# A change to a kernel

A Trainium2 kernel in Tile. Each change is traced through the code before it is run; then its result is given, and at the end why.

## The inputs

From the reference program:

~~~python
D_MODEL = 1024
BATCH = 1
SEQ = 512
DEPTH = 2
GRID_W = 64
CTX_LEN = 256
N_Q_HEADS = 8
N_KV_HEADS = 2
HEAD_DIM = 64
ATTN_WIDTH = N_Q_HEADS * HEAD_DIM
KV_WIDTH = N_KV_HEADS * HEAD_DIM
Q_BLOCK = 128
ROPE_THETA = 10000.0
POOL_WINDOWS = (2, 4, 8, 16)
N_POOL_GROUPS = 4
POOL_GROUP_DIM = 128
POOL_WIDTH = N_POOL_GROUPS * POOL_GROUP_DIM
MIX_IN_WIDTH = ATTN_WIDTH + 2 * KV_WIDTH + POOL_WIDTH
MIX_OUT_WIDTH = ATTN_WIDTH + POOL_WIDTH
CONV_WIDTH = D_MODEL
CONV_K = 3
N_EXPERTS = 16
EXPERT_FF = 1024
CAPACITY_FACTOR = 2
NORM_EPS = 1e-6
DEEPNORM_ALPHA = (2 * DEPTH) ** 0.25
DEEPNORM_BETA = (8 * DEPTH) ** -0.25
kernel_name = 'hybrid_flow_trunk_gqa_pool_shortconv_ecmoe'
_drawn_inputs = setup_inputs
def setup_inputs(seed: int = 0) -> dict:
    key = jax.random.key(seed)
    ks = jax.random.split(key, 24)
    f32 = jnp.float32
    n_even = (DEPTH + 1) // 2
    n_odd = DEPTH // 2
    def dense(k, shape, fan_in, mult=1.0):
        return jax.random.normal(k, shape, f32) * (mult * fan_in ** -0.5)
    def gain(k, shape):
        return 1.0 + 0.02 * jax.random.normal(k, shape, f32)
    def small(k, shape):
        return 0.02 * jax.random.normal(k, shape, f32)
    return {
        'x': jax.random.normal(ks[0], (BATCH, SEQ, D_MODEL), f32),
        'c': jax.random.normal(ks[1], (BATCH, D_MODEL), f32),
        'ctx': jax.random.normal(ks[2], (BATCH, CTX_LEN, D_MODEL), f32),
        'c_ctx': jax.random.normal(ks[3], (D_MODEL,), f32),
        'w_mod': dense(ks[4], (DEPTH, D_MODEL, 6 * D_MODEL), D_MODEL, 0.5),
        'b_mod': 0.01 * jax.random.normal(ks[5], (DEPTH, 6 * D_MODEL), f32),
        'ln_mix_g': gain(ks[6], (DEPTH, D_MODEL)),
        'ln_mix_b': small(ks[7], (DEPTH, D_MODEL)),
        'ln_ffn_g': gain(ks[8], (DEPTH, D_MODEL)),
        'ln_ffn_b': small(ks[9], (DEPTH, D_MODEL)),
        'w_mix_in': dense(ks[10], (n_even, D_MODEL, MIX_IN_WIDTH), D_MODEL),
        'q_norm_g': gain(ks[11], (n_even, HEAD_DIM)),
        'k_norm_g': gain(ks[12], (n_even, HEAD_DIM)),
        'w_pool_grp': dense(ks[13], (n_even, N_POOL_GROUPS, POOL_GROUP_DIM, POOL_GROUP_DIM), POOL_GROUP_DIM),
        'pool_scale': gain(ks[14], (n_even, POOL_WIDTH)),
        'w_mix_out': dense(ks[15], (n_even, MIX_OUT_WIDTH, D_MODEL), MIX_OUT_WIDTH, DEEPNORM_BETA),
        'w_conv_in': dense(ks[16], (n_odd, D_MODEL, 3 * CONV_WIDTH), D_MODEL),
        'conv_w': dense(ks[17], (n_odd, CONV_K, CONV_WIDTH), CONV_K),
        'w_conv_out': dense(ks[18], (n_odd, CONV_WIDTH, D_MODEL), CONV_WIDTH, DEEPNORM_BETA),
        'w_router': dense(ks[19], (DEPTH, D_MODEL, N_EXPERTS), D_MODEL),
        'w_exp_gate': dense(ks[20], (DEPTH, N_EXPERTS, D_MODEL, EXPERT_FF), D_MODEL),
        'w_exp_up': dense(ks[21], (DEPTH, N_EXPERTS, D_MODEL, EXPERT_FF), D_MODEL),
        'w_exp_down': dense(ks[22], (DEPTH, N_EXPERTS, EXPERT_FF, D_MODEL), EXPERT_FF, DEEPNORM_BETA),
    }
def setup_inputs(seed=0):
    import zlib
    import numpy as np
    out = dict(_drawn_inputs(seed))
    spreads = {}
    factors = {'ctx': 8.0,
     'c_ctx': 7.531,
     'b_mod': 8.0,
     'q_norm_g': 8.0,
     'k_norm_g': 8.0,
     'pool_scale': 8.0}
    for name, (base, spread) in spreads.items():
        noise = np.random.default_rng([zlib.crc32(name.encode()), seed]).standard_normal(out[name].shape)
        drawn = base * np.exp(spread * noise) if base else spread * noise
        out[name] = __import__('jax').numpy.asarray(drawn.astype(out[name].dtype))
    for name, factor in factors.items():
        out[name] = (out[name] * factor).astype(out[name].dtype)
    return out
~~~

## The kernel

This version passes the check below. Parts that the changes do not touch are left out, as marked.

~~~python
from contextlib import ExitStack
import numpy as np
import concourse.bass as bass
import concourse.tile as tile
from concourse import mybir
F32 = mybir.dt.float32
F32R = mybir.dt.float32r
BF16 = mybir.dt.bfloat16
AF = mybir.ActivationFunctionType
ALU = mybir.AluOpType
AX = mybir.AxisListType
PSUM = bass.MemoryType.PSUM
P = 128
D = 1024
KO = D // P
S = 512
TT = S // P
C = 256
NH = 8
NKV = 2
HD = 64
KH = KO // 2
KEYS = S + C
KT = KEYS // P
NE = 16
CAP = 64
EPS = 1e-6
ALPHA = (2 * 2) ** 0.25
WIN = (2, 4, 8, 16)
NEG = -1.0
PAD = 8
PW = S + 2 * PAD
_C = {}
# ... lines 34 to 40 stand in the diff
NCONST = _const_layout()
def _const_array():
    a = np.zeros((P, NCONST), np.float32)
    def put(name, v):
        o, n = _C[name]
        a[:, o:o + n] = np.asarray(v, np.float32).reshape(P, n)
    put("ident", np.eye(P))
    put("tri", np.triu(np.ones((P, P))))
    t = np.arange(S)
    row = (t // 64).astype(np.float32)
    col = (t % 64).astype(np.float32)
    inv = (np.float32(10000.0) ** (-np.arange(0, 32, 2, dtype=np.float32) / np.float32(32))).astype(np.float32)
    ang = np.concatenate([row[:, None] * inv, col[:, None] * inv], -1).astype(np.float32)
    cos, sin = np.cos(ang).astype(np.float32), np.sin(ang).astype(np.float32)
    put("cos", np.concatenate([cos, cos], -1).reshape(TT, P, HD).transpose(1, 0, 2))
# ... lines 56 to 65 stand in the diff
    iv = np.ones((4, 16))
    for g, w in enumerate(WIN):
        for i in range(w // 2):
            iv[g, i] = 1.0 / (i + w // 2)
        for i in range(w // 2 - 1):
            iv[g, 8 + i] = 1.0 / (w - 1 - i)
    put("inv", np.broadcast_to(iv, (P, 4, 16)))
    return a
_V = {}
# ... lines 75 to 81 stand in the diff
NVEC = _vec_layout()
def _cols(v):
    v = np.asarray(v)
    return np.moveaxis(v.reshape(v.shape[:-1] + (KO, P)), -1, 0)
def _pk(w):
# ... lines 87 to 89 left out
def _side(w):
    return np.stack([_pk(v) for v in np.split(np.asarray(w), 2, 1)])
def _half(w):
    return np.ascontiguousarray(_pk(w).reshape(P, 2, KO // 2, -1).transpose(1, 0, 2, 3))
def _pack(inp):
    g = {k: np.asarray(v) for k, v in inp.items()}
    o = {}
    o["cst"] = _const_array()
    vec = np.empty((P, NVEC), np.float32)
    def put(name, v):
        a, n = _V[name]
        vec[:, a:a + n] = v.reshape(P, n)
    put("cond", np.stack([_cols(g["c"][0]), _cols(g["c_ctx"])], -1))
    put("bcol", _cols(g["b_mod"].reshape(2, 6, D)))
    put("lng", _cols(np.stack([g["ln_mix_g"][0], g["ln_ffn_g"][0], g["ln_mix_g"][1]])))
    put("lnb", _cols(np.stack([g["ln_mix_b"][0], g["ln_ffn_b"][0], g["ln_mix_b"][1]])))
# ... lines 106 to 111 stand in the diff
    o["x"] = np.ascontiguousarray(g["x"][0].reshape(TT, P, D).transpose(1, 0, 2))
    w = g["w_mod"].reshape(2, KO, P, 6, 4, 256)
    ss = np.stack([w[:, :, :, [0, 1]], w[:, :, :, [3, 4]]], 1)
    ss = ss.transpose(0, 1, 5, 3, 2, 4, 6).reshape(2, 2, 4, P, KO, 512)
    gt = g["w_mod"].reshape(2, KO, P, 6, 2, 512)[:, :, :, [2, 5]].transpose(0, 3, 4, 2, 1, 5)
    o["wmod"] = np.concatenate([ss[:, 0], gt[:, 0], ss[:, 1], gt[:, 1]], 1)
    o["bmod"] = np.ascontiguousarray(g["b_mod"])
    perm = np.concatenate([np.arange(0, HD, 2), np.arange(1, HD, 2)])
    w = g["w_mix_in"][0]
    qk = (np.arange(NH + NKV)[:, None] * HD + perm[None]).reshape(-1)
    o["wqkv"] = _half(np.concatenate([w[:, qk], w[:, 640:768]], 1))
# ... lines 123 to 126 left out
    ci = g["w_conv_in"][0].reshape(KO, P, 3, KO, P)
# ... lines 128 to 133 left out
class Trunk:
    def __init__(self, nc, tc, ins, out, ctx):
        self.nc, self.tc, self.ins, self.out, self.ctx = nc, tc, ins, out, ctx
# ... lines 137 to 143 left out
    def cv(self, name, rows=P):
        o, n = _C[name]
        return self.cst[:rows, o:o + n]
    def vv(self, name):
        o, n = _V[name]
        return self.vec[:, o:o + n]
    def block(self, b, dt=F32, n=4096):
        self.n += 1
        return self.base.tile([P, n], dt, tag=f"B{b}" if isinstance(b, int) else b, name=f"blk{b}_{self.n}")
    def load(self, b, src, n):
        t = self.block(b)
        self.nc.sync.dma_start(t[:, :n], src)
        return t
    def next_load(self, b):
        it = self.queue.pop(0) if self.queue else None
        if it:
            name, src, n = it
            self.w[name] = (self.load(b, src, n), b)
        else:
            self.freed.append(b)
    def rows(self):
        return self.base.tile([P, 512], F32, name="rows", tag="rows")
    def split(self, hi, lo, src, eng=None):
        nc = self.nc
        nc.scalar.copy(hi, src)
        (eng or nc.vector).tensor_tensor(lo, src, hi.bitcast(F32), ALU.subtract)
    def mm3(self, out, ah, al, bh, bl, start, stop):
        mm = self.nc.tensor.matmul
        mm(out, ah, bh, start=start, stop=False)
        mm(out, ah, bl, start=False, stop=False)
        mm(out, al, bh, start=False, stop=stop)
    def rsqrt(self, r, v, pool):
        nc = self.nc
        n = list(v.shape)
        t = pool.tile(n, F32, name="rs_t", tag="rs_t", bufs=2)
        nc.scalar.activation(t, v, AF.Ln)
        nc.scalar.activation(r, t, AF.Exp, scale=-0.5)
        self.newton(r, v, t)
    def newton(self, r, v, t):
        nc = self.nc
        if v.shape[1] == 1:
            nc.vector.scalar_tensor_tensor(t, r, v, r, ALU.mult, ALU.mult)
        else:
            nc.vector.tensor_tensor(t, r, r, ALU.mult)
            nc.vector.tensor_tensor(t, t, v, ALU.mult)
        nc.vector.tensor_scalar(t, t, -0.5, 1.5, ALU.mult, ALU.add)
        nc.vector.tensor_tensor(r, r, t, ALU.mult)
# ... lines 191 to 195 left out
    def ln_finish(self, lt, n_out, y, pool, on_act=False):
        nc = self.nc
        st, mv, s = lt
# ... lines 199 to 206 left out
    def ln_rows(self, layer, ffn, pool, scale=True):
# ... lines 208 to 216 left out
    def residual(self, tt, gb):
# ... lines 218 to 220 left out
        nc.gpsimd.tensor_tensor(a, a, gb[1], ALU.add)
    def bank(self, tag="sc", shape=(P, 512), name="p"):
        return self.ps.tile(list(shape), F32, tag=tag, name=f"{name}_{tag}", bufs=4 if tag == "sc" else 1)
    def mod_a(self, W, R, rows):
        nc = self.nc
        W = W.rearrange("p (k n) -> p k n", k=KO)
        for k in range(KO):
            c = 32 * (k % 4)
            nc.tensor.matmul(R[c:c + 32, :], self.condp[:, k, :], W[:, k], start=k < 4, stop=k >= 4)
        nc.scalar.copy(rows, R)
# ... lines 231 to 237 stand in the diff
        for s in range(dst.shape[1]):
            nc.vector.tensor_tensor(dst[:, s, :, 2 * j:2 * j + 2], p4[:, s], bias, ALU.add)
    def mod_item(self, layer, i, misc):
        nc = self.nc
        name = f"m{layer}_{i}"
        st = {}
        def first():
            W, b = self.w[name]
            st["rows"] = self.rows()
            self.mod_a(W, misc("mod_R"), st["rows"])
            self.next_load(b)
        def second():
            rows = st["rows"]
            g, j = divmod(i, 6)
            if j < 4:
                m = self.mlat[:, g]
                self.mod_cols(layer, g, j, rows, misc("mod_pc"), m[:, None])
                if j == 3:
                    self.fold(self.FG if g else self.NG, m, 2 * layer if g else 1)
                return
            hf = j - 4
            p_b = misc("mod_b")
            if g == 0:
                nc.tensor.matmul(p_b, self.cv("selb"), rows, start=True, stop=True)
                sl = self.m2b[:, hf * 512:(hf + 1) * 512]
                nc.vector.tensor_tensor(sl, p_b, sl, ALU.add)
            else:
                r = slice(64 * hf, 64 * hf + 64)
                nc.tensor.matmul(p_b[r, :], self.cv("selb")[:, 0:64], rows, start=True, stop=True)
                nc.vector.tensor_tensor(self.m5b[r, :], p_b[r, :], self.m5b[r, :], ALU.add)
        return first, second
# ... lines 269 to 276 left out
    def fold(self, GB, m, ln):
        nc = self.nc
        g = self.vv("lng")[:, ln * KO:(ln + 1) * KO]
        b = self.vv("lnb")[:, ln * KO:(ln + 1) * KO]
        nc.vector.tensor_scalar(m[:, 1], m[:, 1], 1.0, None, ALU.add)
        nc.vector.tensor_tensor(GB[:, 0], g, m[:, 1], ALU.mult)
        nc.vector.tensor_tensor(GB[:, 1], b, m[:, 1], ALU.mult)
        nc.vector.tensor_tensor(GB[:, 1], GB[:, 1], m[:, 0], ALU.add)
    def run(self):
        nc, tc, ctx, ins = self.nc, self.tc, self.ctx, self.ins
        self.base = base = ctx.enter_context(tc.tile_pool(name="base", bufs=1))
# ... lines 288 to 294 stand in the diff
        self.FG = base.tile([P, 2, KO], F32, name="FG")
        self.NG = base.tile([P, 2, KO], F32, name="NG")
        self.m5b = base.tile([P, 512], F32, name="m5b")
        self.slotT = base.tile([P, TT, NE], F32, name="slotT")
        self.gateT = base.tile([P, TT, NE], F32, name="gateT")
        self.smc = base.tile([P, 4], F32, name="smc")
        self.slotb = base.tile([NE, S], BF16, name="slotb")
        nc.gpsimd.memset(self.condp, 0.0)
        nc.scalar.activation(self.condp[:, :, 0:2], self.vv("cond").rearrange("p (k s) -> p k s", s=2), AF.Silu)
        nc.scalar.preload_act_table_set("natural_log_exp_and_others")
        def item(name, ap):
            pat = {3: "p a b -> p (a b)", 4: "p a b c -> p (a b c)"}[len(ap.shape)]
            return name, ap.rearrange(pat), int(np.prod(ap.shape[1:]))
        def experts(l):
            return [item(f"{n}{l}_{e}_{h}", ins["w" + n][l, e, h])
                    for e in range(NE) for n in ("g", "u", "d") for h in range(2)]
        ci = [item(f"ci{f}", ins["wci"][f]) for f in range(KO)]
        m = [[item(f"m{l}_{i}", ins["wmod"][l, i]) for i in range(12)] for l in range(2)]
# ... lines 313 to 319 stand in the diff
        self.moe(0)
        self.layer1_mixer()
        self.moe(1)
    def layer0_mixer(self):
        nc, tc, ins, base = self.nc, self.tc, self.ins, self.base
# ... lines 325 to 378 stand in the diff
                    return rows
                def mod0_cols(p, rows):
                    self.mod_cols(0, 0, p, rows, misc("mod_pc"), mc)
# ... lines 382 to 388 stand in the diff
                                                ALU.mult, ALU.add)
                        self.split(hi, lo, xx[:, k])
                def mm_q(k):
                    for t in range(TT):
                        sl = slice(t * P, (t + 1) * P)
                        self.mm3(psq[t], uH[:, k, sl], uL[:, k, sl], wr[:, k % 2, 0, 0:512], wr[:, k % 2, 1, 0:512],
                                 k == 0, k == KO - 1)
                def mm_kv(k):
                    for t in (4, 5, 0, 1, 2, 3):
                        hi, lo = (uH[:, k], uL[:, k]) if t < TT else (uc[:, k, 0], uc[:, k, 1])
                        sl = slice((t % TT) * P, (t % TT + 1) * P)
                        self.mm3(pskv[t // 2][:, t % 2], hi[:, sl], lo[:, sl], wr[:, k % 2, 0, 512:768],
# ... lines 401 to 407 stand in the diff
                    mm_q(2 * p)
                    mm_kv(2 * p)
                    prep(2 * p + 1)
                    if p < 3:
# ... lines 412 to 590 stand in the diff
                while size < w:
                    nxt = bufs[0]
                    bufs.reverse()
                    lo = 2 * size - 1
                    nc.gpsimd.tensor_tensor(nxt[:, lo:PW], cur[:, lo:PW], cur[:, lo - size:PW - size], ALU.add)
                    cur = nxt
                    size *= 2
                src = cur[:, PAD + w // 2 - 1:PAD + w // 2 - 1 + S]
                pin = pp[:, g, PAD:PAD + S]
                nc.vector.scalar_tensor_tensor(pd, src, 1.0 / w, pin, ALU.mult, ALU.subtract)
# ... lines 601 to 605 left out
            def pool_mm(g):
                pg = misc("p_g")
# ... lines 608 to 611 left out
            def norm(i, osb):
# ... lines 613 to 616 left out
                def fin():
                    p_r = misc("p_r")
# ... lines 619 to 622 left out
                    self.split(apH[:, i], apL[:, i], osb)
                return fin
            def pv(i, kt, p_o, pts):
                kv = i // 2
# ... lines 627 to 658 stand in the diff
                        nc.scalar.activation(pt, p_t, AF.Exp)
# ... lines 660 to 686 stand in the diff
        Y = H if layer == 0 else self.A
        wr = self.vv("wr").rearrange("p (l k e) -> p l k e", l=2, k=KO)[:, layer]
        misc = lambda name: self.bank(name=name)
        p_ls = [self.bank(q, (P, NE), "p_l") for q in "gu"]
        p_a = self.bank("d", (NE, S), "p_a")
        steps = [s for l, i in mods for s in self.mod_item(l, i, misc)]
        tail = [s for l, i in tail for s in self.mod_item(l, i, misc)]
        tmp = [sp[:, i * 512:i * 512 + 512] for i in range(2)]
        us = [sp[:, (2 + i) * 512:(3 + i) * 512].rearrange("p (k n) -> p k n", k=KH) for i in range(3)]
        work = sp[:NE, 5 * 512:6 * 512]
# ... lines 697 to 701 left out
        st = wk.tile([P, TT, 4, 6], F32, name="o_st")
        mvs = wk.tile([P, TT, 2], F32, name="o_mv")
        rr = wk.tile([P, TT, 3], F32, name="o_r")
# ... lines 705 to 708 left out
        def consts():
            pc = misc("p_cc")[:, 0:2 * NE].rearrange("p (a e) -> p a e", a=2)
# ... lines 711 to 716 left out
        def project(t, n0, n1):
            sl = slice(t * P, (t + 1) * P)
            p_y = self.bank(name="p_y")[:, 0:n1 - n0]
            o = 512 * (n0 // 512)
            for k in range(KO):
                wh, wl = (v[:, n0 - o:n1 - o] for v in w[n0 // 512][k])
# ... lines 723 to 829 left out
    def topk(self, layer, aff, work, steps):
        nc, tc = self.nc, self.tc
        ident = self.cv("ident")
        with tc.tile_pool(name=f"tk{layer}", bufs=1) as wk:
# ... lines 834 to 863 left out
    def moe(self, layer):
        nc, tc, ins = self.nc, self.tc, self.ins
        last = layer == 1
        H = self.H
        if layer == 0:
            self.A = self.base.tile([P, TT, D], F32, tag="A", name="A")
        A = self.A
        with tc.tile_pool(name=f"ex{layer}", bufs=2) as wk:
# ... lines 872 to 913 left out
                st = wk.tile([P, S], F32R, name="st")
                nc.vector.tensor_scalar(st, pb, self.cv("slot1"), None, ALU.is_equal)
# ... lines 916 to 1030 left out
        sl = slice(b * 256, b * 256 + 256)
        u = wk.tile([P, 2, 256], F32, name="u1t", tag="sel")
        pt = self.bank(shape=(P, 2, 256), name="p_tr")
# ... lines 1034 to 1053 left out
        raw = self.w[f"ci{f}"][0][:, :3072].rearrange("p (b k c) -> p b k c", b=3, k=KO)[:, (1, 2, 0)[b]]
# ... lines 1055 to 1058 left out
        nc, tc, ins, base = self.nc, self.tc, self.ins, self.base
        uH, uL = self.u1
        with tc.tile_pool(name="l1", bufs=1) as pool:
# ... lines 1062 to 1064 left out
            hx = base.tile([P, TT, D], F32, tag="H", name="H")
# ... lines 1066 to 1134 left out
    ins = {k: nc.dram_tensor(k, v.shape, mybir.dt.from_np(v.dtype), kind="ExternalInput").ap()
           for k, v in arrays.items()}
# ... lines 1137 to 1143 left out
~~~

## The check

Each version is built for the chip and then run in the instruction-level simulator with its race detector on. The run must end, and the outputs must be finite and agree with the reference within bounds. A version can fail by a data race, a semaphore race, a deadlock, NaN or inf, wrong values, a read of memory that it has not written, or a refusal by the build. The simulator fills memory that was never written with NaN and refuses most reads of bytes that still belong to an earlier tile. Tile gives a tile its slot at its first write; tiles of one tag take their slots in the order in which the code first writes them, while other ready work may be reordered; a deadlock over slots is found when the kernel is built. The race detector takes semaphore waits and drains, with what follows from them, as order. Queue order serves between TensorE's matmuls and transposes, except in the row-tile case below; on another engine it does not order a compute instruction's write after an earlier compute instruction's read, whatever the distance. It also counts as data races, when nothing orders them, two engines on one PSUM bank and 32-partition quadrant, reads included; two matmuls from different row tiles of one tiling mode into one bank and quadrant; and two Pool instructions in which different Q7 cores both read or both write the same 16 partitions, the cores being counted from each operand's start partition. A wait on an engine's compute instruction covers its earlier compute instructions. Most reads of SBUF or PSUM bytes last written under another tensor's name are refused, padding included.

## Change 1, to the kernel above

~~~diff
--- before.py
+++ after.py
@@ -34,7 +34,7 @@
 def _const_layout():
     off = 0
     for name, n in (("ident", P), ("tri", P), ("cos", TT * HD), ("sin", TT * HD), ("iota", CAP),
-                    ("slot1", 1), ("sel2", 2), ("selb", P), ("inv", 4 * 16)):
+                    ("slot1", 1), ("selb", P), ("inv", 4 * 16)):
         _C[name] = (off, n)
         off += n
     return off
@@ -56,10 +56,6 @@
     put("sin", np.concatenate([-sin, sin], -1).reshape(TT, P, HD).transpose(1, 0, 2))
     put("iota", np.broadcast_to(np.arange(1, CAP + 1), (P, CAP)))
     put("slot1", (np.arange(P) % CAP) + 1)
-    s2 = np.zeros((P, 2))
-    s2[0::32, 0] = 1
-    s2[1::32, 1] = 1
-    put("sel2", s2)
     sb = np.zeros((P, P))
     sb[0::32] = 1
     put("selb", sb)
@@ -75,7 +71,7 @@
 def _vec_layout():
     off = 0
     for name, n in (("cond", KO * 2), ("bcol", 2 * 6 * KO), ("lng", 3 * KO), ("lnb", 3 * KO),
-                    ("pscale", 4), ("convw", 3 * KO), ("wr", 2 * KO * NE)):
+                    ("pscale", 4), ("convw", 3 * KO), ("wr", 2 * KO * NE), ("sel2", 2)):
         _V[name] = (off, n)
         off += n
     return off
@@ -106,6 +102,10 @@
     put("pscale", g["pool_scale"][0].reshape(4, P).T)
     put("convw", np.moveaxis(_cols(g["conv_w"][0]), 1, 2))
     put("wr", np.stack([_pk(g["w_router"][l]) for l in range(2)], 1))
+    s2 = np.zeros((P, 2), np.float32)
+    s2[0::32, 0] = 1
+    s2[1::32, 1] = 1
+    put("sel2", s2)
     o["vec"] = vec
     o["xl"] = _pk(g["x"][0].T)
     o["xctx"] = _pk(g["ctx"][0].T)
@@ -231,7 +231,7 @@
     def mod_cols(self, layer, g, j, rows, pc, dst):
         nc = self.nc
         for b in range(4):
-            nc.tensor.matmul(pc[:, 2 * b:2 * b + 2], rows[:, b * P:(b + 1) * P], self.cv("sel2"),
+            nc.tensor.matmul(pc[:, 2 * b:2 * b + 2], rows[:, b * P:(b + 1) * P], self.vv("sel2"),
                              start=True, stop=True)
         bias = self.vv("bcol").rearrange("p (l i k) -> p l i k", l=2, i=6)[:, layer, 3 * g:3 * g + 2, 2 * j:2 * j + 2]
         p4 = pc[:, 0:8].rearrange("p (t k s) -> p s t k", t=2, k=2)
@@ -288,7 +288,6 @@
         self.cst = base.tile([P, NCONST], F32, name="cst")
         self.vec = base.tile([P, NVEC], F32, name="vec")
         nc.sync.dma_start(self.vec, ins["vec"])
-        nc.sync.dma_start(self.cst, ins["cst"])
         self.condp = base.tile([P, KO, 32], F32, name="condp")
         self.identb = base.tile([NE, NE], BF16, name="identb")
         self.mlat = base.tile([P, 2, 2, KO], F32, name="mlat")
@@ -313,7 +312,7 @@
         wco = [item(f"wco{h}", ins["wco"][h]) for h in range(2)]
         self.item, self.mitems = item, m
         self.w, self.freed = {}, []
-        self.queue = (m[0][4:] + m[1][:1] + [None] + m[1][1:4] + experts(0) + ci[:4] + [None] * 4
+        self.queue = (m[0][4:] + [None] * 2 + m[1][:4] + experts(0) + ci[:4] + [None] * 4
                       + m[1][4:6] + [ci[4]] + m[1][6:8] + ci[5:7] + m[1][8:10] + [ci[7]] + wco + m[1][10:]
                       + experts(1))
         self.layer0_mixer()
@@ -325,54 +324,68 @@
         ident = self.cv("ident")
         with ExitStack() as st:
             pool = st.enter_context(tc.tile_pool(name="l0", bufs=1))
+            ps = st.enter_context(tc.tile_pool(name="l0ps", bufs=1, space=PSUM))
+            bk = lambda tag, name, n=512, bufs=1: ps.tile([P, n], F32, tag=tag, name=name, bufs=bufs)
+            misc = lambda name: bk("misc", name)
             wgrp = pool.tile([P, 4, P], F32, name="wgrp")
             identr = pool.tile([P, P], F32R, name="identr")
             ones = pool.tile([P, 1], F32, name="ones")
+            zero = pool.tile([P, 1], F32, name="zero")
             mc = pool.tile([P, 2, 2, KO], F32, name="mc")
             kH = pool.tile([P, NKV, KEYS], F32R, name="kH")
             kL = pool.tile([66, NKV, KEYS], F32R, name="kL")
             v = pool.tile([P, KT, NKV * HD], F32, name="v")
+            ms = [pool.tile([P, TT, P], F32R, name=f"ms{i}") for i in range(2)]
+            junk = pool.tile([P, KEYS], BF16, name="junk")
+            nmx = pool.tile([P, NH, TT], F32, name="nmx")
+            sm = pool.tile([P, NH, TT], F32, name="sm")
+            ri = pool.tile([P, NH, TT], F32, name="ri")
             with ExitStack() as s2:
                 qp = s2.enter_context(tc.tile_pool(name="l0q", bufs=1))
                 gq = qp.tile([P, 2 * HD], F32, name="gq")
+                khl = qp.tile([P, 2 * KT, P], F32R, name="khl")
+                ssk, rk, tk = (qp.tile([P, 2 * KT], F32, name=f"k_{i}") for i in range(3))
+                ssq, rq, tq = (qp.tile([P, TT, NH], F32, name=f"q_{i}") for i in range(3))
                 nc.gpsimd.dma_start(gq, ins["qkg"].broadcast_to([P, 2 * HD]))
                 nc.gpsimd.dma_start(wgrp, ins["wgrp"])
                 nc.gpsimd.memset(ones, 1.0)
+                nc.gpsimd.memset(zero, 0.0)
                 mi = self.mitems[0]
                 ld = lambda b, it: self.load(b, it[1], it[2])
-                xl = ld(4, self.item("", ins["xl"]))
-                xk = ld(5, self.item("", ins["xctx"]))
-                ps = s2.enter_context(tc.tile_pool(name="l0ps", bufs=1, space=PSUM))
-                psq = [ps.tile([P, 512], F32, name=f"psq{t}") for t in range(TT)]
-                pskv = [ps.tile([P, 2, 256], F32, name=f"pskv{t}") for t in range(3)]
-                misc = lambda name: ps.tile([P, 512], F32, tag="misc", name=name)
-                wq = [None, None]
+                xl, xk = self.block(4), self.block(5)
+                wq = [self.block(1), None]
+                xl3 = xl.rearrange("p (k n) -> p k n", k=KO)
+                xk3 = xk[:, :KO * C].rearrange("p (k n) -> p k n", k=KO)
+                wq3 = lambda h: wq[h][:, :KH * 768].rearrange("p (k n) -> p k n", k=KH)
+                def load_pair(p):
+                    k = slice(2 * p, 2 * p + 2)
+                    if p == 2:
+                        wq[1] = self.block(2)
+                    kk = slice(2 * p % KH, 2 * p % KH + 2)
+                    nc.sync.dma_start(xl3[:, k], ins["xl"][:, k])
+                    nc.sync.dma_start(wq3(p // 2)[:, kk], ins["wqkv"][p // 2][:, kk])
+                    nc.sync.dma_start(xk3[:, k], ins["xctx"][:, k])
                 wm = [None] * 4
                 wm[0] = ld(0, mi[0])
-                wq[0] = ld(1, self.item("", ins["wqkv"][0]))
+                load_pair(0)
+                nc.sync.dma_start(self.cst, ins["cst"])
                 wm[1] = ld(3, mi[1])
-                tab = qp.tile([P, 2, 2, TT, HD], F32, name="tab")
+                load_pair(1)
+                psq2 = [bk("S", f"psq{i}", 1024, 2) for i in range(2)]
+                psq = [psq2[t // 2][:, (t % 2) * 512:(t % 2) * 512 + 512] for t in range(TT)]
+                pskv = [bk("T", "pskv0", bufs=2), bk("T", "pskv1", bufs=2), bk("o", "pskv2")]
+                pskv = [q.rearrange("p (t n) -> p t n", t=2) for q in pskv]
                 nc.vector.tensor_copy(self.identb, self.cv("ident", NE)[:, 0:NE])
                 nc.vector.tensor_copy(identr, ident)
                 for kv in range(NKV):
                     nc.vector.tensor_copy(kL[64:66, kv, :], ones[64:66, :].to_broadcast([2, KEYS]))
-                cs = self.cv("cos").rearrange("p (t i) -> p t i", t=TT)
-                sn = self.cv("sin").rearrange("p (t i) -> p t i", t=TT)
-                nc.vector.tensor_scalar(gq[:, 0:HD], gq[:, 0:HD], HD ** -0.5, None, ALU.mult)
-                for a in range(2):
-                    ga = gq[:, a * HD:(a + 1) * HD]
-                    nc.vector.tensor_tensor(tab[:, a, 0], cs, ga[:, None, :].to_broadcast([P, TT, HD]), ALU.mult)
-                    for e in range(2):
-                        o = slice(32 * e, 32 * e + 32)
-                        x = slice(32 - 32 * e, 64 - 32 * e)
-                        nc.vector.tensor_tensor(tab[:, a, 1, :, o], sn[:, :, o],
-                                                ga[:, None, x].to_broadcast([P, TT, 32]), ALU.mult)
+                for m in ms:
+                    nc.gpsimd.tensor_copy(m.rearrange("p t c -> p (t c)"), zero.to_broadcast([P, TT * P]))
+                nc.gpsimd.tensor_scalar(gq[:, 0:HD], gq[:, 0:HD], HD ** -0.5, None, ALU.mult)
                 uH = self.block(6, F32R).rearrange("p (k n) -> p k n", k=KO)
                 uL = self.block(7, F32R).rearrange("p (k n) -> p k n", k=KO)
                 uc = base.tile([P, KO, 2, C], F32R, tag="A", name="uc")
                 wr = base.tile([P, 2, 2, 768], F32R, tag="H", name="wring")
-                xl3 = xl.rearrange("p (k n) -> p k n", k=KO)
-                xk3 = xk[:, :KO * C].rearrange("p (k n) -> p k n", k=KO)
                 def mod0(p):
                     rows = self.rows()
                     self.mod_a(wm[p], misc("mod_R"), rows)
@@ -382,7 +395,7 @@
                     sc = mc[:, :, 1, 2 * p:2 * p + 2]
                     nc.vector.tensor_scalar(sc, sc, 1.0, None, ALU.add)
                 def prep(k):
-                    w = wq[k // KH][:, :KH * 768].rearrange("p (k n) -> p k n", k=KH)[:, k % KH]
+                    w = wq3(k // KH)[:, k % KH]
                     self.split(wr[:, k % 2, 0], wr[:, k % 2, 1], w)
                     for s, (xx, hi, lo) in enumerate(((xl3, uH[:, k], uL[:, k]), (xk3, uc[:, k, 0], uc[:, k, 1]))):
                         nc.vector.tensor_scalar(xx[:, k], xx[:, k], mc[:, s, 1, k:k + 1], mc[:, s, 0, k:k + 1],
@@ -401,7 +414,7 @@
                                  wr[:, k % 2, 1, 512:768], k == 0 and t % 2 == 0, k == KO - 1 and t % 2 == 1)
                 rows = mod0(0)
                 wm[2] = ld(0, mi[2])
-                wq[1] = ld(2, self.item("", ins["wqkv"][1]))
+                load_pair(2)
                 mod0_cols(0, rows)
                 for p in range(4):
                     prep(2 * p)
@@ -412,179 +425,180 @@
                         rows = mod0(p + 1)
                         if p == 0:
                             wm[3] = ld(3, mi[3])
+                            load_pair(3)
                         if p == 1:
-                            wp = ld(1, self.item("", ins["wp"]))
-                            wmo = [ld(0, self.item("", ins["wmo"][0])), None]
-                        if p == 2:
-                            wmo[1] = ld(3, self.item("", ins["wmo"][1]))
-                    mm_q(2 * p + 1)
-                    if p < 3:
+                            wp = ld(0, self.item("", ins["wp"]))
+                        mm_q(2 * p + 1)
                         mod0_cols(p + 1, rows)
-                    mm_kv(2 * p + 1)
-                self.next_load(2)
-                x = base.tile([P, TT, D], F32, tag="H", name="H")
-                self.H = x
-                pp = x.rearrange("p t d -> p (t d)")[:, 0:4 * PW].rearrange("p (g n) -> p g n", g=4)
-                nc.gpsimd.memset(pp[:, :, 0:PAD], 0.0)
-                nc.gpsimd.memset(pp[:, :, PAD + S:], 0.0)
-                qs = base.tile([P, NH, S], F32R, tag="A", name="qs")
-                wph, wpl = (self.block(b, F32R).rearrange("p (k n) -> p k n", k=KO) for b in (4, 5))
+                        mm_kv(2 * p + 1)
+                wph, wpl = (self.block(b, F32R).rearrange("p (k n) -> p k n", k=KO) for b in (1, 3))
                 wp3 = wp.rearrange("p (k n) -> p k n", k=KO)
                 for k in range(KO):
                     self.split(wph[:, k], wpl[:, k], wp3[:, k])
-                bq = self.block(1, F32R)
+                self.next_load(0)
+                mm_kv(KO - 1)
+                mm_q(KO - 1)
+                s4, s5 = self.block(4), self.block(5)
+                tab = s4[:, 0:1024].rearrange("p (a b t d) -> p a b t d", a=2, b=2, t=TT)
+                kraw, ko, ksq = (s4[:, 1024 + 768 * i:1792 + 768 * i].rearrange("p (t h d) -> p t h d", t=KT, h=NKV)
+                                 for i in range(3))
+                kw = s4[:, 3328:3840].rearrange("p (t h d) -> p t h d", t=TT, h=NKV)
+                oq = s5[:, 0:2048].rearrange("p (t h d) -> p t h d", t=TT, h=NH)
+                wo, sq = (s5[:, 2048 + 1024 * i:3072 + 1024 * i].rearrange("p (t h d) -> p t h d", t=2, h=NH)
+                          for i in range(2))
+                cs = self.cv("cos").rearrange("p (t i) -> p t i", t=TT)
+                sn = self.cv("sin").rearrange("p (t i) -> p t i", t=TT)
+                half = lambda e: slice(32 * e, 32 * e + 32)
+                for a in (1, 0):
+                    ga = gq[:, a * HD:(a + 1) * HD]
+                    nc.gpsimd.tensor_tensor(tab[:, a, 0], cs, ga[:, None, :].to_broadcast([P, TT, HD]), ALU.mult)
+                    for e in range(2):
+                        nc.gpsimd.tensor_tensor(tab[:, a, 1, :, half(e)], sn[:, :, half(e)],
+                                                ga[:, None, half(1 - e)].to_broadcast([P, TT, 32]), ALU.mult)
+                bq = self.block(2, F32R)
                 qm = bq[:, 0:2048].rearrange("p (b h t) -> p b h t", b=2, h=2)
                 qhl = bq[:, 2048:4096].rearrange("p (b h c) -> p b h c", b=2, h=NH)
+                qs = base.tile([P, NH, S], F32R, tag="A", name="qs")
+                x = base.tile([P, TT, D], F32, tag="H", name="H")
+                self.H = x
+                hx = x.rearrange("p t d -> p (t d)")
+                pp = hx[:, 0:4 * PW].rearrange("p (g n) -> p g n", g=4)
+                nc.gpsimd.memset(pp[:, :, 0:PAD], 0.0)
+                nc.gpsimd.memset(pp[:, :, PAD + S:], 0.0)
                 def pbranch(g):
-                    pg = ps.tile([P, 512], F32, tag="misc", name="psp")
+                    pg = bk("T", "psp", bufs=2)
                     sl = slice(g * P, (g + 1) * P)
                     for k in range(KO):
                         self.mm3(pg, wph[:, k, sl], wpl[:, k, sl], uH[:, k], uL[:, k], k == 0, k == KO - 1)
                     nc.scalar.copy(pp[:, g, PAD:PAD + S], pg)
-                ss = qp.tile([P, 6, 10], F32, name="ss")
-                rr = qp.tile([P, 6, 10], F32, name="rr")
-                jk = qp.tile([P, HD], F32, name="jk")
-                nc.gpsimd.memset(ss, 1.0)
-                for t in (4, 5, 0, 1, 2, 3):
-                    pk = pskv[t // 2][:, t % 2]
-                    for h in range(10):
-                        if h < 8 and t >= TT:
-                            continue
-                        src = psq[t][:, h * HD:(h + 1) * HD] if h < 8 else pk[:, (h - 8) * HD:(h - 7) * HD]
-                        nc.scalar.activation(jk, src, AF.Square, accum_out=ss[:, t, h:h + 1])
-                    nc.scalar.copy(v[:, t, :], pk[:, 128:256])
-                khl = qp.tile([P, 2, P], F32R, name="khl")
-                chl = qp.tile([P, 4, P], F32R, name="chl")
-                def rope(t):
-                    pk = pskv[t // 2][:, t % 2]
-                    o = qp.tile([P, 10, HD], F32, name="o", bufs=2)
-                    w = qp.tile([P, 10, HD], F32, name="ow")
-                    for a, h0, h1, src in ((0, 0, 8, psq[t]), (1, 8, 10, pk[:, 0:128])):
-                        n = h1 - h0
-                        s3 = src.rearrange("p (h d) -> p h d", d=HD)
-                        tb = [tab[:, a, b, t][:, None, :].to_broadcast([P, n, HD]) for b in range(2)]
-                        nc.vector.tensor_tensor(o[:, h0:h1], s3, tb[0], ALU.mult)
-                        for e in range(2):
-                            d = slice(32 * e, 32 * e + 32)
-                            x = slice(32 - 32 * e, 64 - 32 * e)
-                            nc.vector.tensor_tensor(w[:, h0:h1, d], s3[:, :, x], tb[1][:, :, d], ALU.mult)
-                    nc.vector.tensor_tensor(o[:, 0:8], o[:, 0:8], w[:, 0:8], ALU.add)
-                    nc.gpsimd.tensor_tensor(o[:, 8:10], o[:, 8:10], w[:, 8:10], ALU.add)
-                    return o
-                def qk_fin(t, o):
-                    r = rr[:, t, :, None].to_broadcast([P, 10, HD])
-                    nc.vector.tensor_tensor(o[:, 0:8], o[:, 0:8], r[:, 0:8], ALU.mult)
-                    nc.gpsimd.tensor_tensor(o[:, 8:10], o[:, 8:10], r[:, 8:10], ALU.mult)
+                def r_norm(r, ss, t):
+                    nc.vector.tensor_scalar(ss, ss, 1.0 / HD, EPS, ALU.mult, ALU.add)
+                    nc.scalar.activation(t, ss, AF.Ln)
+                    nc.scalar.activation(r, t, AF.Exp, scale=-0.5)
+                    self.newton(r, ss, t)
+                for b in (2, 0, 1):
+                    nc.scalar.copy(kraw[:, 2 * b:2 * b + 2], pskv[b][:, :, 0:128].rearrange("p t (h d) -> p t h d", h=NKV))
+                nc.scalar.activation(ksq, kraw, AF.Square)
+                for b in (2, 0, 1):
+                    nc.scalar.copy(v[:, 2 * b:2 * b + 2, :], pskv[b][:, :, 128:256])
+                nc.vector.tensor_reduce(ssk, ksq.rearrange("p t h d -> p (t h) d"), AX.X, ALU.add)
+                tb = lambda i, n: tab[:, 1, i, :, None, :].to_broadcast([P, TT, NKV, HD])[..., n]
+                nc.gpsimd.tensor_tensor(ko[:, 0:TT], kraw[:, 0:TT], tb(0, slice(0, HD)), ALU.mult)
+                for e in range(2):
+                    nc.gpsimd.tensor_tensor(kw[..., half(e)], kraw[:, 0:TT, :, half(1 - e)], tb(1, half(e)), ALU.mult)
+                nc.gpsimd.tensor_tensor(ko[:, 0:TT], ko[:, 0:TT], kw, ALU.add)
+                nc.gpsimd.tensor_tensor(ko[:, TT:KT], kraw[:, TT:KT],
+                                        gq[:, None, None, HD:2 * HD].to_broadcast([P, 2, NKV, HD]), ALU.mult)
+                r_norm(rk, ssk, tk)
+                k3 = ko.rearrange("p t h d -> p (t h) d")
+                nc.gpsimd.tensor_tensor(k3, k3, rk[:, :, None].to_broadcast([P, 2 * KT, HD]), ALU.mult)
+                def q_rope(t):
+                    s3 = psq[t].rearrange("p (h d) -> p h d", d=HD)
+                    nc.scalar.activation(sq[:, t % 2], s3, AF.Square)
+                    tb = [tab[:, 0, i, t][:, None, :].to_broadcast([P, NH, HD]) for i in range(2)]
+                    nc.vector.tensor_tensor(oq[:, t], s3, tb[0], ALU.mult)
+                    for e in range(2):
+                        nc.vector.tensor_tensor(wo[:, t % 2, :, half(e)], s3[:, :, half(1 - e)], tb[1][:, :, half(e)],
+                                                ALU.mult)
+                    nc.vector.tensor_reduce(ssq[:, t], sq[:, t % 2], AX.X, ALU.add)
+                    nc.gpsimd.tensor_tensor(oq[:, t], oq[:, t], wo[:, t % 2], ALU.add)
+                def q_norm(t):
+                    nc.vector.tensor_tensor(oq[:, t], oq[:, t], rq[:, t, :, None].to_broadcast([P, NH, HD]), ALU.mult)
                     q = qhl[:, t % 2]
-                    self.split(q[:, :, 0:HD], q[:, :, HD:P], o[:, 0:8])
-                    nc.gpsimd.tensor_copy(khl[:, :, 0:HD], o[:, 8:10])
-                    nc.gpsimd.tensor_tensor(khl[:, :, HD:P], o[:, 8:10], khl[:, :, 0:HD].bitcast(F32), ALU.subtract)
-                def ctx_fin():
-                    kn = qp.tile([P, 2, NKV, HD], F32, name="kn", tag="ow")
-                    nc.vector.tensor_tensor(kn, pskv[2][:, :, 0:128].rearrange("p t (h d) -> p t h d", h=NKV),
-                                            rr[:, 4:6, 8:10, None].to_broadcast([P, 2, NKV, HD]), ALU.mult)
-                    k4 = kn.rearrange("p t h d -> p (t h) d")
-                    nc.vector.tensor_tensor(k4, k4, gq[:, None, HD:2 * HD].to_broadcast([P, 4, HD]), ALU.mult)
-                    self.split(chl[:, :, 0:HD], chl[:, :, HD:P], k4)
-                def put_k(pt, sl):
-                    nc.scalar.copy(kH[0:64, :, sl], pt[0:64])
-                    nc.scalar.copy(kH[64:128, :, sl], pt[0:64])
-                    nc.vector.tensor_copy(kL[0:64, :, sl], pt[64:128])
-                def ctx_trans():
-                    pt = ps.tile([P, 2, NKV, P], F32, tag="pskv2", name="ctr")
-                    for i in range(4):
-                        nc.tensor.matmul(pt[:, i // 2, i % 2], chl[:, i], identr, start=True, stop=True)
+                    self.split(q[:, :, 0:HD], q[:, :, HD:P], oq[:, t])
+                def k_trans(i):
+                    pt = bk("o", "ktr").rearrange("p (t h c) -> p t h c", t=2, h=NKV)
                     for t in range(2):
-                        o = S + t * P
-                        put_k(pt[:, t], slice(o, o + P))
-                def qk_trans(t):
+                        for h in range(NKV):
+                            nc.tensor.matmul(pt[:, t, h], khl[:, 4 * i + 2 * t + h], identr, start=True, stop=True)
+                    d = lambda a: a[:, :, 2 * i * P:(2 * i + 2) * P].rearrange("p h (t c) -> p t h c", t=2)
+                    nc.scalar.copy(d(kH[0:64]), pt[0:64])
+                    nc.vector.tensor_copy(d(kH[64:128]), pt[0:64])
+                    nc.scalar.copy(d(kL[0:64]), pt[64:128])
+                def q_trans(t):
                     sl = slice(t * P, (t + 1) * P)
-                    pt = ps.tile([P, 2, P], F32, tag="pskv2", name="ktr")
-                    for i in range(2):
-                        nc.tensor.matmul(pt[:, i], khl[:, i], identr, start=True, stop=True)
-                    put_k(pt, sl)
                     for g in range(2):
-                        pt = ps.tile([P, 4, P], F32, tag=f"psq{t}" if g else "pskv2", name="qtr")
+                        pt = bk("misc" if g else "o", "qtr").rearrange("p (h c) -> p h c", h=4)
                         for i in range(4):
                             nc.tensor.matmul(pt[:, i], qhl[:, t % 2, 4 * g + i], identr, start=True, stop=True)
                         if g:
                             nc.scalar.copy(qs[:, 4 * g:4 * g + 4, sl], pt)
                         else:
                             nc.vector.tensor_copy(qs[:, 4 * g:4 * g + 4, sl], pt)
-                o0 = rope(0)
-                ssf, rrf = (a.rearrange("p t h -> p (t h)") for a in (ss, rr))
-                nc.vector.tensor_scalar(ssf, ssf, 1.0 / HD, EPS, ALU.mult, ALU.add)
-                self.rsqrt(rrf, ssf, qp)
-                ctx_fin()
+                def s_tile(h, t):
+                    kv = h // 4
+                    sl = slice(t * P, (t + 1) * P)
+                    p_s = bk("S", "p_s", 1024, 2)[:, 0:KEYS]
+                    for a, b in ((0, 512), (512, KEYS)):
+                        nc.tensor.matmul(p_s[:, a:b], qs[:, h, sl], kH[:, kv, a:b], start=True, stop=False)
+                        nc.tensor.matmul(p_s[:, a:b], qs[0:64, h, sl], kL[0:64, kv, a:b], start=False, stop=True)
+                    nc.vector.tensor_reduce(nmx[:, h, t:t + 1], p_s, AX.X, ALU.max, negate=True)
+                    nc.scalar.activation(junk, p_s, AF.Exp, bias=nmx[:, h, t:t + 1], accum_out=sm[:, h, t:t + 1])
                 pbranch(0)
-                ctx_trans()
-                for t in range(TT):
-                    o1 = rope(t + 1) if t < 3 else None
-                    qk_fin(t, o0)
-                    o0 = o1
-                    if t < 3:
-                        pbranch(t + 1)
-                    qk_trans(t)
-            self.attention(pool, identr, kH, kL, v, pp, wgrp, qs, qm)
-        A0 = self.apH, self.apL
-        self.H = x
-        nc.gpsimd.dma_start(x, ins["x"])
-        w = [[], []]
-        for h, (bh, bl) in ((0, (5, 1)), (1, ("A", 0))):
-            raw = wmo[h].rearrange("p (k n) -> p k n", k=KO)
-            wh, wl = (self.block(q, F32R).rearrange("p (k n) -> p k n", k=KO) for q in (bh, bl))
-            for k in range(KO):
-                w[h].append((wh[:, k], wl[:, k]))
-                self.split(*w[h][k], raw[:, k])
-        self.next_load(3)
+                q_rope(0)
+                q_rope(1)
+                self.split(khl[:, :, 0:HD], khl[:, :, HD:P], k3)
+                pair = lambda a, t: a[:, t:t + 2].rearrange("p t h -> p (t h)")
+                r_norm(*(pair(a, 0) for a in (rq, ssq, tq)))
+                q_norm(0)
+                pbranch(1)
+                q_norm(1)
+                q_trans(0)
+                for i in (2, 0, 1):
+                    k_trans(i)
+                q_rope(2)
+                q_rope(3)
+                q_trans(1)
+                pbranch(2)
+                r_norm(*(pair(a, 2) for a in (rq, ssq, tq)))
+                q_norm(2)
+                for t in range(2):
+                    for h in range(2):
+                        s_tile(h, t)
+                q_trans(2)
+                q_norm(3)
+                q_trans(3)
+                pbranch(3)
+            self.attention(pool, ps, identr, kH, kL, v, pp, wgrp, qs, qm, ms, nmx, sm, ri, s_tile)
         self.ps = self.ctx.enter_context(tc.tile_pool(name="sums", bufs=1, space=PSUM))
         with tc.tile_pool(name="l0m", bufs=1) as wk:
-            self.mix_out(0, *A0, w, self.b6, wk, [(1, i) for i in range(2)], [(1, 2), (1, 3)],
-                         ((5, 1), (0, 4, 7), (6,)))
-    def attention(self, pool, identr, kH, kL, v, pp, wgrp, qs, qm):
+            self.mix_out(0, self.apH, self.apL, self.wmix, self.b6, wk, [(1, 0), (1, 1)], [(1, 2), (1, 3)],
+                         ((0, 3), (2, 1, 7), (6,)))
+    def x_load(self):
+        self.H = self.base.tile([P, TT, D], F32, tag="H", name="H")
+        self.nc.gpsimd.dma_start(self.H, self.ins["x"])
+    def attention(self, pool, ps, identr, kH, kL, v, pp, wgrp, qs, qm, ms, nmx, sm, ri, s_tile):
         nc, tc, ins, base = self.nc, self.tc, self.ins, self.base
         ident = self.cv("ident")
+        bk = lambda tag, name, n=512, bufs=1: ps.tile([P, n], F32, tag=tag, name=name, bufs=bufs)
+        misc = lambda name: bk("misc", name)
         self.b6 = b6 = self.block(6)
         ptv = b6[:, 0:3072].rearrange("p (b n) -> p b n", b=6)
         apL = self.apL = self.block(7, F32R).rearrange("p (k n) -> p k n", k=KO)
-        apH = self.apH = self.block(4, F32R).rearrange("p (k n) -> p k n", k=KO)
+        apH = self.apH = self.block(1, F32R).rearrange("p (k n) -> p k n", k=KO)
+        self.next_load(3)
+        wmo = [self.load(b, self.item("", ins["wmo"][h])[1], 4096).rearrange("p (k n) -> p k n", k=KO)
+               for h, b in ((0, 4), (1, 5))]
         self.load_gates(0, b6[:, 3072:4096])
-        self.next_load(5)
         hx = self.H.rearrange("p t d -> p (t d)")
         wa, wb = (hx[:, (4 + i) * PW:(5 + i) * PW] for i in range(2))
         pd = hx[:, 6 * PW:6 * PW + S]
-        with tc.tile_pool(name="l0a", bufs=1) as wk, tc.tile_pool(name="l0ps_c", bufs=1, space=PSUM) as ps:
-            zero = wk.tile([P, 1], F32, name="zero")
-            nc.gpsimd.memset(zero, 0.0)
-            ms = []
-            for i in range(2):
-                m = wk.tile([P, TT, P], F32R, name=f"ms{i}")
-                nc.gpsimd.tensor_copy(m.rearrange("p t c -> p (t c)"), zero.to_broadcast([P, TT * P]))
-                ms.append(m)
-            misc = lambda name: ps.tile([P, 512], F32, tag="misc", name=name)
-            nmx = wk.tile([P, NH, TT], F32, name="nmx")
-            sm = wk.tile([P, NH, TT], F32, name="sm")
-            ri = wk.tile([P, NH, TT], F32, name="ri")
-            def s_tile(h, t):
-                kv = h // 4
-                sl = slice(t * P, (t + 1) * P)
-                p_s = ps.tile([P, KEYS], F32, tag="S", name="p_s", bufs=2)
-                for a, b in ((0, 512), (512, KEYS)):
-                    nc.tensor.matmul(p_s[:, a:b], qs[:, h, sl], kH[:, kv, a:b], start=True, stop=False)
-                    nc.tensor.matmul(p_s[:, a:b], qs[0:64, h, sl], kL[0:64, kv, a:b], start=False, stop=True)
-                nc.vector.tensor_reduce(nmx[:, h, t:t + 1], p_s, AX.X, ALU.max, negate=True)
-                junk = wk.tile([P, KEYS], BF16, name="junk")
-                nc.scalar.activation(junk, p_s, AF.Exp, bias=nmx[:, h, t:t + 1], accum_out=sm[:, h, t:t + 1])
-            def m_rows(h):
-                b = (h // 2) % 2
+        self.wmix = [[], []]
+        def w_tiles(h, blocks):
+            t = [base.tile([P, KO, 512], F32R, tag=b, name=f"wmo{h}{b}") for b in blocks]
+            self.wmix[h] = [(t[0][:, k], t[1][:, k]) for k in range(KO)]
+        with tc.tile_pool(name="l0a", bufs=1) as wk:
+            def m_prep(h):
                 m = ms[h % 2]
-                nc.gpsimd.tensor_copy(qm[0:64, b, h % 2], qs[0:64, h])
+                nc.gpsimd.tensor_copy(qm[0:64, (h // 2) % 2, h % 2], qs[0:64, h])
                 nc.vector.tensor_copy(m[:, :, 64], nmx[:, h, :])
                 nc.vector.tensor_tensor(m[:, :, 65], nmx[:, h, :], m[:, :, 64].bitcast(F32), ALU.subtract)
+            def m_rows(h):
+                m = ms[h % 2]
                 p_m = misc("p_m")
                 for t in range(TT):
                     nc.tensor.matmul(p_m[:, t * P:(t + 1) * P], m[:, t, :], identr, start=True, stop=True)
-                nc.scalar.copy(qm[64:66, b, h % 2], p_m[64:66])
+                nc.scalar.copy(qm[64:66, (h // 2) % 2, h % 2], p_m[64:66])
             def pool_group(g):
                 w = WIN[g]
                 cur, size, bufs = pp[:, g], 1, [wa, wb]
@@ -627,32 +641,37 @@
                 for a in range(2):
                     nc.tensor.matmul(p_o[64 * a:64 * a + 64], v[:, kt, kv * HD:(kv + 1) * HD], pts[a],
                                      start=kt == 0, stop=kt == KT - 1)
-            def s_list(i):
-                return [(2 * i + a, t) for a in range(2) for t in range(TT)]
-            for ht in s_list(0):
-                s_tile(*ht)
-            m_rows(0)
-            m_rows(1)
-            late = []
-            lag = None
-            pi = 4
             def end_pair(i, p_o):
                 osb = wk.tile([P, 512], F32, name="osb", bufs=2)
                 nc.scalar.copy(osb, p_o)
                 return norm(i, osb)
+            s_tile(0, 2)
+            s_tile(0, 3)
+            m_prep(0)
+            s_tile(1, 2)
+            s_tile(1, 3)
+            m_prep(1)
+            late = []
+            mods = [self.mod_item(0, i, misc) for i in range(4, 12)]
+            first = mods.pop(0)
+            first[0]()
+            m_rows(0)
+            first[1]()
+            m_rows(1)
+            lag = None
             for i in range(4):
-                todo = s_list(i + 1) if i < 3 else []
+                todo = [(2 * i + 2 + a, t) for a in range(2) for t in range(TT)] if i < 3 else []
                 p_o = None
                 kv = i // 2
                 pool_group(i)
-                for _ in range(2):
-                    late += self.mod_item(0, pi, misc)
-                    pi += 1
+                for _ in range(3 if i < 2 else 1):
+                    if mods:
+                        late += mods.pop(0)
                 for kt in range(KT):
                     sl = slice(kt * P, (kt + 1) * P)
                     pts = []
                     for a in range(2):
-                        p_t = ps.tile([P, 512], F32, tag="T", name="p_t", bufs=2)
+                        p_t = bk("T", "p_t", bufs=2)
                         nc.tensor.matmul(p_t, kH[:, kv, sl], qs[:, 2 * i + a], start=True, stop=False)
                         nc.tensor.matmul(p_t, kL[0:66, kv, sl], qm[0:66, i % 2, a], start=False, stop=True)
                         pt = ptv[:, (2 * kt + a) % 6]
@@ -660,27 +679,42 @@
                         pts.append(pt)
                     for _ in range(2):
                         if todo:
-                            s_tile(*todo.pop(0))
+                            h, t = todo.pop(0)
+                            s_tile(h, t)
+                            if t == TT - 1:
+                                m_prep(h)
                     if lag:
                         li, lkt, lpts = lag
                         if lkt == 0:
-                            p_o = ps.tile([P, 512], F32, tag="o", name="p_o")
+                            p_o = bk("o", "p_o")
                         pv(li, lkt, p_prev if lkt == KT - 1 else p_o, lpts)
                         if lkt == KT - 1:
                             late.insert(0, end_pair(li, p_prev))
                     lag = (i, kt, pts)
                     if kt == 3:
                         pool_mm(i)
+                        if i == 3:
+                            self.x_load()
                     if kt >= 4 and i < 3:
                         m_rows(2 * i + 2 + kt - 4)
                     if kt not in (0, 3) and late:
                         late.pop(0)()
+                    if i == 3:
+                        if kt == 0:
+                            w_tiles(0, ("B0", "B3"))
+                        for k in ((0, 1), (2,), (3,), (4, 5), (6,), (7,))[kt]:
+                            self.split(*self.wmix[0][k], wmo[0][:, k])
                 p_prev = p_o
+            self.next_load(4)
             pv(*lag[:2], p_prev, lag[2])
             fin = end_pair(3, p_prev)
             while late:
                 late.pop(0)()
             fin()
+            w_tiles(1, ("A", "B2"))
+            for k in range(KO):
+                self.split(*self.wmix[1][k], wmo[1][:, k])
+            self.next_load(5)
     def mix_out(self, layer, aH, aL, w, sp, wk, mods, tail, free):
         nc, tc = self.nc, self.tc
         H, m2b, FG = self.H, self.m2b, self.FG
~~~

### Trace

**Step 1. The hunks.**
- Constants: `sel2` leaves `_C` for `_V`. `mod_cols` reads `self.vv("sel2")`.
- `run`: the `cst` load moves into `layer0_mixer`. The queue holds two `None` after `m[0][4:]`, and then `m[1][:4]`.
- `layer0_mixer`, front: one PSUM pool `l0ps` (tags `misc`, `S`, `T`, `o`) for the whole mixer. `ms`, `junk`, `nmx`, `sm`, `ri` and `zero` move to `l0`. Loads go by pairs. `wp` is in B0, `wph`/`wpl` in B1/B3.
- Q/K part: scratch in new B4/B5 tiles, `bq` in B2, K work on Pool, first `s_tile`s early.
- Attention: `m_prep` splits off `m_rows`; mods are redistributed; `wmo` splits go into B0/B3 and A/B2; `x_load` moves in.
- `mix_out`: `free` becomes `((0, 3), (2, 1, 7), (6,))`.

**Step 2. Constants.** `vec` is loaded by `nc.sync.dma_start(self.vec, ins["vec"])` before any mod. `put("sel2", s2)` fills [128, 2] with rows 0 and 1 of each 32, the former values. `vec` grows by 8 bytes and `cst` shrinks by 8. The first printed reads of `cst` bytes are `identb` and `identr`, traced after `nc.sync.dma_start(self.cst, ins["cst"])`. `mod_a` reads nothing of `cst`: its inputs are the loaded weights and `condp`, whose values come from `vec`. Every printed `cv("sel2")` is gone; omitted lines cannot be checked.

**Step 3. PSUM.** `S` is 1024 fp32, two banks, times two bufs: 4. `T` gives 2, `o` 1, `misc` 1, eight in all, exactly the PSUM skill page's count. Pool `sums` opens after `st` closes. Tag order on `S`: `psq2[0]`, `psq2[1]`, then `p_s`. All `q_rope` reads are traced before the first `s_tile`. On `T`, `psp` follows `pskv0/1`, whose readers (`kraw`, `v`) precede `pbranch(0)`. On `o`, `qtr` follows `pskv2`, and `ktr` follows `qtr`. No holder needs a later tile of its own tag.

**Step 4. Pair loads.** p=0: `kk` 0:2 of half 0; p=1: 2:4; p=2: B2 and 0:2 of half 1; p=3: 2:4. `prep(0)`, `prep(1)` use pair 0; `prep(4)` uses pair 2, loaded before the loop; `prep(6)` uses pair 3, loaded at p=0. Each slice has a writer first. At p=3 the second `mm_q`/`mm_kv` move behind the loop as `mm_kv(KO - 1)` and `mm_q(KO - 1)`, with `stop` still at k=7. `wr[:, 1]` is not rewritten after `prep(7)`.

**Step 5. Scratch layout.** B4: `tab` 0–1024, `kraw` to 1792, `ko` to 2560, `ksq` to 3328, `kw` to 3840. B5: `oq` 0–2048, `wo` to 3072, `sq` to 4096. Nothing overlaps. Is any of it read unwritten? `tab[:, a, 1]` is filled by both halves e=0,1; `kw` likewise; `ko` in 0:4 and 4:6; `kraw` by b=2,0,1. Every Pool operand is SBUF; Pool never touches `psq` or `pskv`, the access the Trainium skill's PSUM page forbids. VectorE has one PSUM input in `q_rope`.

**Step 6. K and Q values.** RoPE then row scaling equals the former order, as the gains are in `tab`. Context uses `gq[HD:2*HD]` then `rk`. `khl` index `4*i+2*t+h` is ((2i+t)·2+h), matching "(t h)"; for i=2 the columns start at 512. `kH` gets hi in both halves, `kL[0:64]` lo, and `kL[64:66]` keeps its ones. `q_norm(2)` overwrites `qhl[:, 0]` after `q_trans(0)`. ScalarE and VectorE both read `pt` and `psq`; Tile serialises two engines on one bank within a tensor.

**Step 7. Scores.** Early tiles cover (0,0),(1,0),(0,1),(1,1); attention adds t=2,3 for h=0,1 before `m_prep(0)`, `m_prep(1)`. In trip i, kt=1 ends h=2i+2 and kt=3 ends h=2i+3; `m_rows` follow at kt=4,5. `ms[h % 2]` is rewritten only in the next trip. `qm` half (i+1)%2 was last read in trip i−1.

**Step 8. The late list and queue.** `next_load(0)` takes m0_4, `next_load(3)` takes m0_5; firsts alternate B0/B3 up to m0_10 (B0) and m0_11 (B3). Item 4 runs before the loop. Trip 0 adds 6 steps and pops 4. Trip 1 pops fin0, 7a, 7b, 8a. Trip 2 pops fin1, 8b, 9a, 9b. Trip 3 pops fin2, 10a (kt=2), 10b, 11a (kt=5). 10a and 11a take the two `None`; `next_load(4)` then gets m1_0 and `next_load(5)` m1_1, as `mods` needs. `late` drains 11b.

**Step 9. A slot cycle on B0/B3?** At i=3, kt=0, `w_tiles(0, ("B0", "B3"))` and the first `split` are traced before 10a and 11a read the older B0 and B3 tiles. In strict order this would lock: ScalarE's copy waits for 10a, which is traced behind score tiles needing ScalarE exponentials. Tile, however, gives the slot at first write and lets other ready work go ahead. The older tiles are already loaded (8a, 9a), so first-write order per tag holds. Does 10a or 11a depend on a split? They need `rows`, `misc` and the loaded weights; none is reached from `wmix`, whose readers are in `mix_out`. The B4 load of m1_0 does wait for the splits, but 11a does not wait for it. So the splits are delayed and no cycle closes.

**Step 10. Other tags.** `x_load` makes a new H tile at kt=3, after `pool_group(3)` and `pool_mm(3)`, the last users of `pp` and `pd`. A/B2 are rewritten after the loop, when `qs` and `qm` are done. B1/B7 become `apH`/`apL` after `pbranch(3)`. In `mix_out`, `free` returns 0,3 (w[0]), 2,1,7 and 6; 4 and 5 return through the mod items, so all eight blocks return.

**Step 11. `freed`.** The two `None` put 0 and 3 into `self.freed`; formerly one entry, 5, stood there. Its reader is left out, so no finding rests on it.

**Step 12. Space.** `l0` gains about 6 KiB (`ms` 4096, `junk` 1536, small ones); `l0q` loses `tab`, `chl`, `o`, `ow` (about 13.5 KiB) and gains about 5 KiB in `khl`. The early peak falls; in attention the tiles only change pool.

**Step 13. Weighing.** No certain fault appears. The riskiest new access is the split into B0/B3 ahead of 10a/11a; it closes because neither `self.mod_a(W, misc("mod_R"), st["rows"])` nor its inputs depend on `wmix`. Next come the unseen use of `freed` and a slot refusal by the build. The forecast is a pass.

Verdict before the run: it passes the check (chance of passing: 73 in 100).

### Result

The version deadlocked.

~~~text
DeadlockException: Deadlock detected!
Tile H_1574 (needed by I-1575, InstDMACopy from kernel.py::569) is waiting for a slot of tag 'H' (without tag= or offset=, a tile's tag is its name) of pool 'base' (bufs=1); all of that tag's slots are held by H_564.
Tile wmo0B0_1508 (needed by I-1510, InstTensorCopy from kernel.py::168) is waiting for a slot of tag 'B0' of pool 'base' (bufs=1); all of that tag's slots are held by blk0_28_1291.
Tile blk4_30_1618 (needed by I-1619, InstDMACopy from kernel.py::155) is waiting for a slot of tag 'B4' of pool 'base' (bufs=1); all of that tag's slots are held by blk4_22_850.
Tile p_t_1535 (needed by I-1536, InstMatmult from kernel.py::675) is waiting for a slot of tag 'T' of pool 'l0ps' (bufs=2); all of that tag's slots are held by p_t_1514, p_t_1518.
If the tiles on a line above must be live at the same time, raise bufs= for their tag or give some of them another tag.
  line 1172, in kernel: with tile.TileContext(nc) as tc:
~~~

## Trying a fix

Step 9 saw the wait and dismissed it. `wmo0B0_1508` gets its slot at ScalarE's copy I-1510, the first split at i=3, kt=0; `blk0_28_1291` holds B0. By the load order that is m0_10, whose reader 10a is popped only at kt=2. The copy stays ahead of the exponentials that empty `p_t_1514` and `p_t_1518`, so `p_t_1535` at kt=2 gets no T slot and TensorE never reaches 10a. The H line waits for work behind this, the B4 line for the splits. The change put `w_tiles(0, ("B0", "B3"))` ahead of 10a and 11a; B3 has the same slip. It is enough that both precede the first split. Popping at every kt supplies that and keeps the splits spread over trip 3.

~~~diff
--- before.py
+++ after.py
@@ -698,5 +698,5 @@
                     if kt >= 4 and i < 3:
                         m_rows(2 * i + 2 + kt - 4)
-                    if kt not in (0, 3) and late:
+                    if late:
                         late.pop(0)()
                     if i == 3:
~~~

Trip 0 now pops 5a to 7b; trip 1 pops fin0, 8a to 9b and 10a; trip 2 pops fin1, 10b, 11a and 11b. So B0 and B3 have had their last readers before trip 3, whose only pop is fin2. Loads keep their order, with the two `None` at 10a and 11a. No space is added. More uses of `misc` stand close together, but each follows the earlier one in code. A fault in the left-out block release remains possible. Chance of passing: 77 in 100.

The patched version passed the check.

The pass confirms that moving 10a and 11a ahead of `w_tiles(0, ("B0", "B3"))` cures the fault for the check; the patched version was not run on a chip. The order of the copy and the exponentials on ScalarE is inferred, as the message names slots. The patch gives up keeping kt=0 and kt=3 free of deferred steps. Alternatively, and untried here, `w_tiles(0, ("B0", "B3"))` and its splits could follow 11a's pop at kt=5.

## Why change 1 failed

The deciding rule builds on the message: the next tile of a tag with bufs=1 waits until the holder is released, so, once the engines keep to the order of the code, the holder's last reader must not depend on work queued behind the new tile's first write. Before the change, `wmo` was split after attention had drained `late`, so every layer-0 mod item had already read its block.

On a chip. The build stops while the instructions are being ordered, so no program exists and nothing reaches a chip.

The trace in hindsight. Step 9 went wrong. It had the right place and the cycle ("In strict order this would lock"), then closed it with "Tile, however, gives the slot at first write and lets other ready work go ahead". That other work may be reordered does not show that this work would be. It then asked only whether 10a needs data from a split, and dropped the score tiles that it had just put ahead of 10a.

The printed code showed the order that makes the link once ScalarE and TensorE keep to it: `T` slots are freed through `nc.scalar.activation(pt, p_t, AF.Exp)`, which at kt=1 is traced after the first splits on ScalarE, and the kt=2 `p_t` matmuls are traced before 10a on TensorE.

Step 8's pops recount correctly, and already put 10a at kt=2 and 11a at kt=5, after `w_tiles` at kt=0. Step 3's "No holder needs a later tile of its own tag" is false as well, because it never crossed the PSUM tags with B0: the `T` holders `p_t_1514` and `p_t_1518` wait, through the copy into B0, for 10a, which stands behind the later `T` tile `p_t_1535`. Step 13 repeats step 9's closing.

To carry over. When a change writes a new tile into a tag whose slots are all held, count the deferred steps to see whether the old tile's last reader is traced before that first write; where it is traced later, do not count on reordering when the reader stands behind work whose slots the writing engine frees.
